# A change to a kernel

A Trainium2 kernel in raw Bass. Each change is traced through the code before it is run; then its result is given, and at the end why.

## The inputs

From the reference program:

~~~python
D_MODEL = 1024
BATCH = 1
SEQ = 256
DEPTH = 2
GRID_W = 64
CTX_LEN = 256
EPS = 1e-6
NEG_INF = -1e30
NA_HEADS = 8
NA_HEAD_DIM = 64
NA_WIDTH = NA_HEADS * NA_HEAD_DIM
NA_KH = 8
NA_KW = 16
SGU_GROUPS = 8
SGU_WIDTH = D_MODEL - NA_WIDTH
SGU_GROUP_DIM = SGU_WIDTH // SGU_GROUPS
SGU_CHUNK = 128
HYB_IN = 3 * NA_WIDTH + 2 * SGU_WIDTH
RET_HEADS = 8
RET_QK_DIM = D_MODEL // RET_HEADS
RET_V_DIM = 2 * RET_QK_DIM
RET_QK_WIDTH = RET_HEADS * RET_QK_DIM
RET_V_WIDTH = RET_HEADS * RET_V_DIM
RET_CHUNK = 128
RET_IN = 2 * RET_QK_WIDTH + 2 * RET_V_WIDTH
ROPE_BASE = 10000.0
D_FF = 2816
CONV_W = 3
N_EVEN = (DEPTH + 1) // 2
N_ODD = DEPTH // 2
N_META = 16
A_HEADS = 4
A_WIDTH = D_MODEL
A_HEAD_DIM = A_WIDTH // A_HEADS
A_CHUNK = 64
B_WIDTH = D_MODEL
B_BLOCKS = 8
B_BLOCK_DIM = B_WIDTH // B_BLOCKS
B_CONV = 4
LRU_C = 8.0
C_HEADS = D_MODEL // 128
C_QK_DIM = D_MODEL // (2 * C_HEADS)
C_V_DIM = 2 * C_QK_DIM
ROT_DIM = C_QK_DIM // 4
ROPE_THETA = 500000.0
Q_BLOCK = 128
def setup_inputs(seed=0):
    out = dict(first_inputs(seed))
    for name, value in second_inputs(seed + 1).items():
        if name != "x":
            out[name + "_2"] = value
    return out
def setup_inputs(seed=0):
    import zlib
    import numpy as np
    out = dict(_drawn_inputs(seed))
    spreads = {}
    factors = {'na_rpb': 21.572,
     'ffn_conv_b': 3.295,
     'lru_conv_b_2': 3.748,
     'lru_b_r_2': 64.0,
     'lru_b_i_2': 63.764,
     'c_lambda_2': 8.0,
     'c_subln_2': 3.688}
    for name, (base, spread) in spreads.items():
        noise = np.random.default_rng([zlib.crc32(name.encode()), seed]).standard_normal(out[name].shape)
        drawn = base * np.exp(spread * noise) if base else spread * noise
        out[name] = __import__('jax').numpy.asarray(drawn.astype(out[name].dtype))
    for name, factor in factors.items():
        out[name] = (out[name] * factor).astype(out[name].dtype)
    return out
~~~

## The kernel

This version passes the check below. Parts that the changes do not touch are left out, as marked.

~~~python
from contextlib import ExitStack
import math
import numpy as np
import concourse.bass as bass
from concourse import mybir
F32 = mybir.dt.float32
F32R = mybir.dt.float32r
ALU = mybir.AluOpType
ACT = mybir.ActivationFunctionType
AX = mybir.AxisListType
P = 128
D = 1024
DC = D // P
# ... lines 14 to 28 left out
    at, n = {}, 0
# ... lines 30 to 35 left out
        at[name] = n
# ... lines 37 to 44 left out
        self.cut = self.half * self.width // K
# ... lines 46 to 65 left out
def _number(projections):
    slot, tile, freed, before = 0, 0, {"act": 0, "dve": 0}, None
    for p in projections:
        p.slot0, p.tile0, p.freed0 = slot, tile, freed[p.freed_by]
        p.handover = (before, freed[before]) if before not in (None, p.freed_by) else None
        slot, tile = slot + p.n, tile + p.n * p.tiles
        freed[p.freed_by] += p.n
        before = p.freed_by
        p.last = False
# ... lines 75 to 90 left out
def each_slot(eng, p, body, peel=False, after=None):
    if after:
        for s in range(p.n):
            body(Step(p, None, s))
            after(s)
        return
    first = min(2, p.n) if p.peel or peel else 0
    pairs = (p.n - 1 - first) // 2
    if pairs < 2:
        pairs = 0
    for s in range(first):
        body(Step(p, None, s))
    if pairs:
        with eng.Fori(0, pairs) as i:
            for b in range(2):
                body(Step(p, i, first + b))
    for s in range(first + 2 * pairs, p.n):
        body(Step(p, None, s))
def stack_kernel(nc, t, out, layers):
    proj = _number(layers)
    ctx = ExitStack()
    with ctx:
        base = 16512
        def at(name, shape, offset, dt=F32):
            assert offset + 4 * int(np.prod(shape[1:])) <= 229344 - base, name
            return nc.alloc_sbuf_tensor_at(name, shape, dt, offset=base + offset)
        KB = 1024
# ... lines 118 to 121 left out
        HB = 4352 * 4
        h0 = 64 * KB
        c0 = h0 + 2 * HB
        at_const = [c0]
        def const(name, shape):
            t = at(name, shape, at_const[0])
            at_const[0] += (4 * int(np.prod(shape[1:])) + 31) // 32 * 32
            return t
        vec = const("vec", [P, NVEC])
        ident = const("ident", [P, P])
        ones = const("ones", [P, P])
        flip = const("flip", [P, P])
        swap_ret = const("swap_ret", [P, P])
        swap_c = const("swap_c", [P, P])
        head_sel = const("head_sel", [P, 4, P])
        one_row = const("one_row", [P, T2])
# ... lines 138 to 144 stand in the diff
        A = at_const[0]
        H_hi = {T1: at("Hhi512", [P, DC, T1], h0, F32R), SEQ: at("Hhi256", [P, 16, SEQ], h0, F32R),
                T2: at("Hhi272", [P, 16, T2], h0, F32R)}
        H_lo = {T1: at("Hlo512", [P, DC, T1], h0 + HB, F32R), SEQ: at("Hlo256", [P, 16, SEQ], h0 + HB, F32R),
                T2: at("Hlo272", [P, 16, T2], h0 + HB, F32R)}
# ... lines 150 to 153 left out
        root = at("root", [P, T1], nt0 + 6 * KB)
        rstd = at("rstd", [P, T1], nt0 + 8 * KB)
        nt = at("nt", [P, 2, T1], nt0 + 10 * KB)
# ... lines 157 to 163 stand in the diff
                T2: at("Flo272", [P, MLH, T2], A + 38 * KB, F32R)}
        cgu = at("cgu", [P, 2, 2, T1], A + 60 * KB)
        sg = at("sg", [P, 2, T1], A + 68 * KB)
# ... lines 167 to 169 left out
        u_sb = at("u_sb", [P, 4, T1], A + 8 * KB)
        v_sb = at("v_sb", [P, 4, 512], A + 16 * KB)
        k_sb = at("k_sb", [P, 4, T1], A + 24 * KB)
        q_sb = at("q_sb", [P, 4, T1], A + 32 * KB)
# ... lines 174 to 204 left out
        m0, m1 = h0 + 8 * 4 * T2, h0 + HB + 8 * 4 * T2
# ... lines 206 to 222 left out
        wk = ctx.enter_context(nc.psum_tensor("wk", [P, 4, 512], F32))
        acc = ctx.enter_context(nc.psum_tensor("acc", [P, 4, 512], F32))
        sems = {}
        def sem(name):
            sems[name] = ctx.enter_context(nc.semaphore(name))
            return sems[name]
# ... lines 229 to 244 left out
        def stream_weights(sp):
            for p in layers:
                src = t["w_" + p.name]
                def load(slot, r, value):
                    if value is not None:
                        sp.wait_ge(lo_done, 2 * value)
                    sp.dma_start(w_raw[:, r, 0:p.width], slot).then_inc(w_loaded[r], 16)
# ... lines 252 to 261 left out
        def split_hi(act, st):
# ... lines 263 to 269 left out
            for a, b in ((0, q.cut), (q.cut, q.width)):
                act.activation(w_hi[:, r, a:b], w_raw[:, r, a:b], ACT.Copy).then_inc(hi_done, 1)
# ... lines 272 to 280 left out
        def split_first(eng):
            q = layers[0]
            for i, (a, b) in enumerate(((0, q.cut), (q.cut, q.width))):
                if eng is nc.scalar:
                    eng.wait_ge(w_loaded[0], 16)
                    eng.activation(w_hi[:, 0, a:b], w_raw[:, 0, a:b], ACT.Copy).then_inc(hi_done, 1)
                else:
                    eng.wait_ge(hi_done, i + 1)
                    eng.tensor_tensor(w_lo[:, 0, a:b], w_raw[:, 0, a:b], w_hi[:, 0, a:b].bitcast(F32),
                                      ALU.subtract).then_inc(lo_done, 1)
        def project(pe, name, x_hi, x_lo, need=None, after=None):
# ... lines 292 to 294 left out
            def slot(st):
# ... lines 296 to 299 left out
                first = need is not None and st.i is None and st.b == 0
# ... lines 301 to 335 left out
        def load_biases(pool):
            rows = t["na_rpb"].tensor
            for s in range(2):
                for h in range(8):
                    src = bass.AP(rows, h * 465 + (5 - s) * 31 + 15 - 63, [[1, GRID_W], [31, 6], [1, GRID_W]])
# ... lines 341 to 346 left out
        def V(name, i=0, n=1):
            return vec[:, VEC[name] + i:VEC[name] + i + n]
        def Vd(name, i):
# ... lines 350 to 361 stand in the diff
                pool.dma_start(ada_ring[:, r, :], t["w_ada"][ADA_FIRST + r]).then_inc(ada_ring_loaded[r], 16)
# ... lines 363 to 443 stand in the diff
                for j in parts:
                    part, one = [(1, 1.0), (2, 0.0), (4, 1.0), (5, 0.0)][j]
                    ins = dve.scalar_tensor_tensor(gains[:, layer, j, s, :], mod[:, layer, 8 * part:8 * part + 8, s], one,
# ... lines 447 to 456 stand in the diff
        def ada_gain(layer, j):
            return lambda s, c: gains[:, layer, j, s, c:c + 1]
        def ada_shift(layer, part):
            return lambda s, c: mod[:, layer, 8 * part + c, s:s + 1]
        NORMS = [(T1, 0, BOTH, ada_gain(0, 0), ada_shift(0, 0)), (T1, 0, BOTH, ada_gain(0, 2), ada_shift(0, 3)),
                 (T1, 0, BOTH, ada_gain(1, 0), ada_shift(1, 0)), (SEQ, LAT, ONLY, ada_gain(1, 2), ada_shift(1, 3))]
        for name, i in [("norm_mix", 0), ("norm_mlp", 0), ("norm_mix", 8), ("norm_mlp", 8), ("norm_final", 0)]:
            NORMS.append((T2, X2, [(0, 0, T2)], lambda s, c, name=name, i=i: V(name, i + c), None))
# ... lines 465 to 471 left out
        def x_ready_for(eng, j, c):
# ... lines 473 to 476 left out
            else:
                p = proj[("ab_out1", "mlp0_out1", "c_out", "mlp1_out1")[j - 5]]
# ... lines 479 to 489 left out
        def act_norm(act, j, meanwhile=None):
            n, x0, groups, gain, shift = NORMS[j]
            if j == 0:
                act.wait_ge(s_vec, 16)
            for c in range(DC):
                x_ready_for(act, j, c)
                if c >= 2:
                    act.wait_ge(nsq_used, DC * j + c - 1)
                act.activation(sq[:, c % 2, 0:n], X[:, c, x0:x0 + n], ACT.Square).then_inc(nsq_ready, 1)
            act.wait_ge(nsq_used, DC * (j + 1))
            act.activation(root[:, 0:n], wk[:, 0, 0:n], ACT.Sqrt, bias=V("eps"), scale=1.0 / D).then_inc(root_ready, 1)
            if meanwhile:
                meanwhile()
            if j < 3:
                act.wait_ge(s_gain, j + 1)
            for c in range(DC):
                act.wait_ge(nt_ready, DC * j + c + 1)
                if c >= 2 and j != FINAL:
                    act.wait_ge(h_ready, DC * j + c - 1)
                if c >= 2 and j == FINAL:
                    act.wait_ge(s_out[c % 2], 16 * (c // 2))
                for i, (s, a, b) in enumerate(groups):
                    kw = {} if shift is None else {"bias": shift(s, c)}
                    ins = act.activation(n32[:, c % 2, a:b], nt[:, c % 2, a:b], ACT.Identity, scale=gain(s, c), **kw)
                ins.then_inc(n32_ready, 1)
                if j == FINAL:
                    continue
                act.wait_ge(n32_ready, DC * j + c + 1)
                act.activation(H_hi[n][:, c, 0:n], n32[:, c % 2, 0:n], ACT.Copy).then_inc(hhi_ready, 1)
        def dve_norm(dve, j, meanwhile=None):
            n, x0, groups, gain, shift = NORMS[j]
            dve.wait_ge(root_ready, j + 1)
            dve.reciprocal(rstd[:, 0:n], root[:, 0:n]).then_inc(rstd_ready, 1)
            if meanwhile:
                meanwhile()
            dve.wait_ge(rstd_ready, j + 1)
            def lo(c):
                dve.wait_ge(hhi_ready, DC * j + c + 1)
                dve.tensor_tensor(H_lo[n][:, c, 0:n], n32[:, c % 2, 0:n], H_hi[n][:, c, 0:n].bitcast(F32),
                                  ALU.subtract).then_inc(h_ready, 1)
            for c in range(DC):
                if c >= 2:
                    dve.wait_ge(n32_ready, DC * j + c - 1)
                dve.tensor_tensor(nt[:, c % 2, 0:n], X[:, c, x0:x0 + n], rstd[:, 0:n], ALU.mult).then_inc(nt_ready, 1)
                if c >= 1 and j != FINAL:
                    lo(c - 1)
            if j != FINAL:
                lo(DC - 1)
# ... lines 538 to 543 left out
        def dve_y(dve, name, add=None):
            p = proj[name]
            n = p.T
            def slot(st):
                split_lo(dve, st)
                for c in range(p.C):
# ... lines 550 to 552 left out
                    if add:
                        dve.wait_ge(freed["dve"], proj[add].freed0 + st.s + 1)
# ... lines 555 to 581 left out
        def pe_residual(pe, r):
            n = RES[r][0]
            pe.wait_ge(ysq_used, DC * (r + 1))
            pe.matmul(wk[:, 1, 0:n], ones[:, :], sq_acc[:, 0:n], start=True, stop=True).then_inc(ysum_ready, 1)
        def act_residual(act, r):
            n = RES[r][0]
            act.wait_ge(ysum_ready, r + 1)
            act.activation(root[:, 0:n], wk[:, 1, 0:n], ACT.Sqrt, bias=V("eps"), scale=1.0 / D).then_inc(yroot_ready, 1)
# ... lines 590 to 612 left out
        def act_ffn_in(act, layer, half):
            p = proj[ffn_name(layer, half, "in")]
            n, f0 = p.T, (2 * layer + half) * FFH
            def slot(st):
                split_hi(act, st)
                f, r = st.s + f0, st.parity()
                for c in range(2):
# ... lines 620 to 623 left out
                    act.activation(cgu[:, r, c, 0:n], acc_tile(p, r, c), ACT.Identity,
                                   bias=Vd("conv_b", m + layer * 44), scale=Vd("conv_w", m + (layer * 3 + 1) * 44))\
                        .then_inc(conv_mid, 1)
                act.wait_ge(conv_gate, f + 1)
                act.activation(sg[:, r, 0:n], cgu[:, r, 0, 0:n], ACT.Silu).then_inc(silu_done, 1)
            each_slot(act, p, slot)
        def dve_ffn_in(dve, layer, half):
# ... lines 631 to 634 left out
            def slot(st):
# ... lines 636 to 650 left out
        def pool_hidden(pool, p, f0, left, right, ready):
            n = p.T
            def slot(st):
# ... lines 654 to 676 left out
        def act_gelu(act, name, dst, func=ACT.Gelu_apprx_tanh, after=None):
            p = proj[name]
            def slot(st):
                split_hi(act, st)
                for c in range(2):
                    m = st.s * 2 + c
                    act.wait_ge(acc_ready, st.tile(c))
                    o = dst[:, m, 0:p.T] if st.i is None else dst[:, bass.ds(m, 1), 0:p.T]
                    ins = act.activation(o, acc_tile(p, st.parity(), c), func)
                    if c == 1:
                        ins.then_inc(freed["act"], 1)
            each_slot(act, p, slot, after=after)
        def dve_copy(dve, name, dst, m0=0, after=None):
            p = proj[name]
            def slot(st):
                split_lo(dve, st)
                for c in range(2):
                    m = st.s * 2 + (c + m0)
                    dve.wait_ge(acc_ready, st.tile(c))
                    o = dst[:, m, 0:p.T] if st.i is None else dst[:, bass.ds(m, 1), 0:p.T]
                    ins = dve.tensor_copy(o, acc_tile(p, st.parity(), c))
                    if c == 1:
                        ins.then_inc(freed["dve"], 1)
            each_slot(dve, p, slot, after=after)
        def dve_copy_tokens(dve, name, dst, after=None):
            p = proj[name]
            def slot(st):
                split_lo(dve, st)
                for j in range(2):
                    dve.wait_ge(acc_ready, st.tile(2 * j + 1))
                    o = dst[:, 2 * j:2 * j + 2, st.s * 256:st.s * 256 + 256] if st.i is None \
                        else dst[:, 2 * j:2 * j + 2, bass.ds(st.s * 256, 256)]
                    ins = dve.tensor_copy(o, acc[:, 2 * st.parity() + j, :].rearrange("p (c n) -> p c n", c=2))
                ins.then_inc(freed["dve"], 1)
            each_slot(dve, p, slot, after=after)
        def all_freed(eng, name):
            p = proj[name]
            eng.wait_ge(freed[p.freed_by], p.freed0 + p.n)
        sgu_sum, sgu_cent, sgu_sq, sgu_sqsum = sem("sgu_sum"), sem("sgu_centred"), sem("sgu_square"), sem("sgu_square_sum")
# ... lines 716 to 722 stand in the diff
            pe.wait_ge(s_const2, N_CONST2)
            all_freed(pe, "hyb_g")
# ... lines 725 to 737 stand in the diff
                for c in range(4):
                    mm = pe.transpose(turned(tt)[:, c * P:(c + 1) * P], g_sb[:, c, tt * P:(tt + 1) * P], ident[:, :])
                mm.then_inc(sgu_tr, 1)
            pe.wait_ge(sgu_copied, 4)
            for c in range(4):
# ... lines 743 to 746 left out
                for half in range(2):
                    g = 2 * c + half
                    for tt in range(4):
                        mm = pe.matmul(wk[64 * half:64 * half + 64, c % 2, tt * P:(tt + 1) * P],
                                       gT[:, tt, g * 64:(g + 1) * 64], sgu_w[:, g, :], start=True, stop=True)
                mm.then_inc(sgu_mixed, 1)
        def act_sgu(act):
            for c in range(4):
                act.wait_ge(sgu_cent, c + 1)
                if c >= 2:
                    act.wait_ge(sgu_sqsum, c - 1)
# ... lines 758 to 763 stand in the diff
            for c in range(4):
                act.wait_ge(sgu_gated, 2 * c + 2)
                act.activation(H_hi[T1][:, 4 + c, :], u_sb[:, c, :], ACT.Copy).then_inc(sgu_hi, 1)
        def dve_sgu(dve, link):
# ... lines 768 to 777 left out
            all_freed(dve, "hyb_u")
            dve.wait_ge(s_const2, N_CONST2)
            for c in range(4):
                dve.wait_ge(sgu_mixed, c + 1)
                bias = sgu_b[:, c, :].rearrange("p (a q) -> p a q", a=1).to_broadcast([P, 4, P])
                dve.tensor_tensor(sgu_t[:, c % 2, :].rearrange("p (n q) -> p n q", q=P),
                                  wk[:, c % 2, :].rearrange("p (n q) -> p n q", q=P), bias, ALU.add).then_inc(sgu_gated, 1)
                dve.wait_ge(sgu_gated, 2 * c + 1)
                dve.tensor_tensor(u_sb[:, c, :], u_sb[:, c, :], sgu_t[:, c % 2, :], ALU.mult).then_inc(sgu_gated, 1)
# ... lines 787 to 790 left out
        NU = 32
# ... lines 792 to 796 left out
        s_flip, s_flipped = sem("rpb_flip_ready"), sem("rpb_flipped")
        def pe_rpb(pe, first, last):
# ... lines 799 to 801 left out
            for b in range(first, last):
                if b >= 3:
                    pe.wait_ge(s_flipped, b - 2)
                pe.matmul(wk[:, b % 3, :], flip[:, :], flat[:, b * 512:(b + 1) * 512], start=True, stop=True)\
                    .then_inc(s_flip, 1)
        def act_rpb(act, first, last):
            flat = rpb[:, :, :, :].rearrange("p h j k -> p (h j k)")
            for b in range(first, last):
                act.wait_ge(s_flip, b + 1)
                act.activation(flat[:, b * 512:(b + 1) * 512], wk[:, b % 3, :], ACT.Copy).then_inc(s_flipped, 1)
        def pool_rpb(pool, link):
            pool.wait_ge(s_flipped, 6)
            for s in range(2):
# ... lines 815 to 818 left out
                ins = pool.affine_select(out=upper, in_=upper, compare_op=ALU.is_ge, fill=NEG, base=7 - 16,
                                         pattern=[[0, 48], [-1, 48]], channel_multiplier=1)
# ... lines 821 to 826 stand in the diff
                if u >= 2:
                    pe.wait_ge(at_scaled, u - 1)
                b = 64 * (h % 2)
                pe.matmul(acc[:, u % 2, 0:keys_of(u)], q_sb[b:b + 64, h // 2, tt * P:(tt + 1) * P],
                          k_sb[b:b + 64, h // 2, 0:keys_of(u)], start=True, stop=True).then_inc(at_s, 1)
            def turn(u):
# ... lines 833 to 835 left out
                for kt in range(keys_of(u) // P):
                    mm = pe.transpose(acc[:, 2 + u % 2, kt * P:(kt + 1) * P], s_sb[:, u % 3, kt * P:(kt + 1) * P], ident[:, :])
                mm.then_inc(at_tr, 1)
            def values(pair):
# ... lines 840 to 844 left out
                for kt in range(n):
                    mm = pe.matmul(wk[b:b + 64, pair % 2, 0:256], v_sb[:, kt, h * 64:h * 64 + 64], pT[:, pair % 2, kt, :],
# ... lines 847 to 851 left out
            for u in range(NU):
                if u + 2 < NU:
                    scores(u + 2)
# ... lines 855 to 862 stand in the diff
            def probs(u):
                act.wait_ge(at_max, u + 1)
# ... lines 865 to 868 left out
                act.activation(s, s, ACT.Exp, bias=tiny[:, m:m + 1], accum_out=tiny[:, m + 1:m + 2]).then_inc(at_exp, 1)
            def copy(u):
# ... lines 871 to 874 left out
                act.activation(pT[:, pair % 2, 0:n, (u % 2) * P:(u % 2) * P + P],
                               acc[:, 2 + u % 2, 0:n * P].rearrange("p (k q) -> p k q", q=P), ACT.Copy).then_inc(at_pt, 1)
            def hi(pair):
                act.wait_ge(at_o, pair + 1)
                h, x = pair // 2, (pair % 2) * CTX
                b = 64 * (h % 2)
                act.activation(H_hi[T1][b:b + 64, h // 2, x:x + 256], wk[b:b + 64, pair % 2, 0:256], ACT.Copy)\
# ... lines 882 to 891 stand in the diff
            hi(NU // 2 - 1)
        def dve_attn(dve, link):
            dve.wait_ge(s_rpb, 1)
            def scale(u):
                h, tt, s = u // 4, u % 4, s_sb[:, u % 3, :]
# ... lines 897 to 899 left out
                ins = dve.tensor_scalar(s[:, 0:CTX], acc[:, u % 2, 0:CTX], 0.125, None, ALU.mult)
                if tt >= 2:
                    j = 2 - 2 * (tt - 2)
                    for b in (0, 64):
                        ins = dve.scalar_tensor_tensor(
                            s[b:b + 64, CTX:T1], acc[b:b + 64, u % 2, CTX:T1], 0.125,
# ... lines 906 to 1013 left out
        def act_ret(act):
            def decay(h):
# ... lines 1016 to 1022 left out
                for kt in range(2):
                    act.activation(d[:, kt, :], dist[:, :], ACT.Exp, scale=V("decay", h), bias=tiny[:, B1 + 8 * kt + h:B1 + 8 * kt + h + 1])
                    act.activation(r_e[:, kt, :], dist[:, :], ACT.Exp, scale=tiny[:, NDEC + h:NDEC + h + 1],
                                   bias=tiny[:, B2 + 8 * kt + h:B2 + 8 * kt + h + 1])
                act.wait_ge(r_arg, 2 * h + 2)
                act.activation(d[:, 2:4, :], d[:, 2:4, :], ACT.Exp).then_inc(r_exp, 1)
            def copy(h):
                act.wait_ge(r_o, h + 1)
                act.activation(ro[:, h, :, :], wk[:, h % 2, :].rearrange("p (c n) -> p c n", c=2), ACT.Copy).then_inc(r_oc, 1)
            def root_of(h):
# ... lines 1033 to 1035 left out
                act.activation(r_rs[:, 0, :], wk[:, 3, 0:256], ACT.Sqrt, bias=V("eps"), scale=1.0 / 256).then_inc(r_root, 1)
# ... lines 1037 to 1041 left out
            def hi(h):
                act.wait_ge(r_mixed, 2 * h + 2)
                act.activation(H_hi[SEQ][:, 2 * h:2 * h + 2, :], r_mix[:, :, :], ACT.Copy).then_inc(r_hi, 1)
# ... lines 1045 to 1074 left out
        def dve_ret(dve):
            def arg(h):
# ... lines 1077 to 1079 left out
                dve.tensor_scalar(d, r_dist[:, 0, :, :], V("decay", h), None, ALU.mult).then_inc(r_arg, 1)
# ... lines 1081 to 1129 left out
        def act_mlp_in(act, layer, half):
            p = proj[f"mlp{layer}_in{half}"]
            g0 = (2 * layer + half) * p.n
            def slot(st):
# ... lines 1134 to 1143 left out
        def pool_mlp_in(pool, layer, half):
            p = proj[f"mlp{layer}_in{half}"]
            g0 = (2 * layer + half) * p.n
            def slot(st):
# ... lines 1148 to 1161 left out
        def dve_add(dve, name, after=None, meanwhile={}):
            p = proj[name]
            def slot(st):
# ... lines 1165 to 1167 left out
                for c in range(p.C):
# ... lines 1169 to 1171 left out
                    if after and c == 0:
                        dve.wait_ge(freed["dve"], proj[after].freed0 + st.s + 1)
# ... lines 1174 to 1201 left out
        AT = 64
# ... lines 1203 to 1276 left out
        def act_turn_values(act, vT, g0, banks, turns, which=range(6)):
            for i in which:
                (t0, n), half = TILES2[i // 2], i % 2
                act.wait_ge(s_vt, g0 + i + 1)
                act.activation(vT[0:n, i // 2, half * 512:half * 512 + 512], banks[0:n, 4 - turns + i % turns, :],
                               ACT.Copy).then_inc(s_vtc, 1)
# ... lines 1283 to 1325 left out
        def act_mlstm(act):
            act.wait_ge(s_aTc, 2)
            for h in range(MH):
                act.wait_ge(m_b, h + 1)
                for st, (t0, n) in enumerate(TILES2):
                    if h >= 1:
                        act.wait_ge(m_pt, 3 * (h - 1) + st + 1)
                    act.activation(m_Dk[0:n, st, t0:T2], wk[0:n, 0, t0:T2], ACT.Exp, scale=-1.0,
                                   bias=tiny[0:n, AT + 4 * st + h:AT + 4 * st + h + 1]).then_inc(m_D, 1)
# ... lines 1335 to 1338 left out
                act.activation(m_ad[:, :], acc[:, 3, 0:T2], ACT.Abs).then_inc(m_e, 1)
# ... lines 1340 to 1342 left out
                act.activation(m_rt[:, 0, :], acc[:, 3, 0:T2], ACT.Sqrt, bias=V("eps"), scale=1.0 / 256).then_inc(m_root, 1)
                act.wait_ge(m_out, 2 * h + 2)
                act.activation(H_hi[T2][:, 2 * h:2 * h + 2, :], m_h[:, :, :], ACT.Copy).then_inc(m_hi, 1)
# ... lines 1346 to 1389 left out
        def pe_lru(pe):
            for i in range(16):
# ... lines 1392 to 1395 left out
                pe.matmul(acc[:, i % 3, 0:T2], lru_w[:, which, c, :], XC[:, c, :], start=True, stop=True).then_inc(l_gate, 1)
        def act_lru(act):
            for i in range(16):
                c, which = i // 2, i % 2
                act.wait_ge(l_gate, i + 1)
                act.activation((R, I)[which][:, c, :], acc[:, i % 3, 0:T2], ACT.Sigmoid,
                               bias=V("lru_b_i" if which else "lru_b_r", c)).then_inc(l_act, 1)
# ... lines 1403 to 1414 left out
            act.activation(H_hi[T2][:, 8:16, :], XC[:, :, :], ACT.Copy).then_inc(l_hi, 1)
# ... lines 1416 to 1467 left out
        def pe_diff(pe):
# ... lines 1469 to 1498 left out
            def total(h):
                pe.wait_ge(c_sq, 2 * h + 2)
                pe.matmul(wk[:, 2 + h % 2, 0:T2], ones[:, :], csq[:, h % 2, :], start=True, stop=True).then_inc(c_var, 1)
# ... lines 1502 to 1512 left out
        def act_diff(act):
# ... lines 1514 to 1537 left out
            def square(h):
# ... lines 1539 to 1541 left out
                act.activation(co[:, h % 2, :], wk[:, 2 + h % 2, 0:T2], ACT.Copy).then_inc(c_sq, 1)
                act.activation(csq[:, h % 2, :], wk[:, 2 + h % 2, 0:T2], ACT.Square).then_inc(c_sq, 1)
            def root_of(h):
# ... lines 1545 to 1547 left out
                act.activation(crt[:, 0, :], wk[:, 2 + h % 2, 0:T2], ACT.Sqrt, bias=V("eps"), scale=1.0 / P).then_inc(c_root, 1)
            def hi(h):
                act.wait_ge(c_fin, 2 * h + 2)
                act.activation(H_hi[T2][:, h, :], co[:, h % 2, :], ACT.Copy).then_inc(c_hi, 1)
# ... lines 1552 to 1562 left out
        def dve_diff(dve, link):
# ... lines 1564 to 1571 left out
            def scale(w):
# ... lines 1573 to 1579 left out
                dve.scalar_tensor_tensor(s, acc[0:n, b:b + 2, 0:keys], 0.125, mask, ALU.mult, ALU.add).then_inc(c_scaled, 1)
# ... lines 1581 to 1610 left out
                    finish((w - 9) // 3)
                if w % 3 == 1 and w >= 10:
                    lo((w - 10) // 3)
# ... lines 1614 to 1621 stand in the diff
            dve_y(dve, ffn_name(layer, 0, "out"))
            dve_ffn_in(dve, layer, 1)
            dve_y(dve, ffn_name(layer, 1, "out"), add=ffn_name(layer, 0, "out"))
# ... lines 1625 to 1637 stand in the diff
                sp.wait_ge(n32_ready, DC * FINAL + c + 1)
                sp.dma_start(out[:, c, :], n32[:, c % 2, META:T2]).then_inc(s_out[c % 2], 16)
            for s in s_out:
                sp.wait_ge(s, 16 * DC // 2)
# ... lines 1642 to 1644 left out
        def _(sp):
            load_ada_first(sp)
            stream_weights(sp)
            store_out(sp)
        @block.scalar
# ... lines 1650 to 1666 stand in the diff
            for name in ("ret_k", "ret_v", "ret_q"):
                act_plain(act, name)
            act_gelu(act, "ret_g", rg, ACT.Silu)
# ... lines 1670 to 1672 left out
            act_norm(act, 3)
            act_ffn(act, 1, 3)
            act_norm(act, 4)
            act_plain(act, "ab_if")
            act_gates(act)
            act_plain(act, "ab_qk")
            act_plain(act, "ab_v")
            act_gelu(act, "ab_o", og, ACT.Sigmoid, after=lambda s: act_turn_values(act, vT, 0, wk, 2, TURNS[s]))
            act_plain(act, "ab_xb")
            act_gelu(act, "ab_gate", gate)
            act_mlstm(act)
            act_lru(act)
            act_plain(act, "ab_out1")
            act_norm(act, 5)
            act_mlp(act, 0)
            act_norm(act, 6)
            for name in ("c_q", "c_k", "c_v"):
                act_plain(act, name)
            act_diff(act)
            act_plain(act, "c_out")
            act_norm(act, 7)
            act_mlp(act, 1)
            act_norm(act, 8)
# ... lines 1696 to 1707 stand in the diff
            dve_residual(dve, 0)
            dve_norm(dve, 1)
            dve_ffn(dve, 0, 1)
            dve_norm(dve, 2, meanwhile=lambda: dve_mod_rest(dve, link, 1))
            dve_copy(dve, "ret_k", rk)
            dve_copy_tokens(dve, "ret_v", rv, after=lambda s: dve_rope(dve, rope_items(), [s], SEQ, rope_ret, r_rope, 0))
            dve_decays(dve)
            dve_copy(dve, "ret_q", rq)
            dve_plain(dve, "ret_g", after=lambda s: dve_rope(dve, rope_items(), [RH + s], SEQ, rope_ret, r_rope, 0))
# ... lines 1717 to 1719 left out
            dve_norm(dve, 3)
            dve_ffn(dve, 1, 3)
            dve_norm(dve, 4)
            dve_gates(dve, link)
            dve_copy(dve, "ab_qk", qk)
            dve_copy(dve, "ab_v", vF, after=lambda s: dve_gate_logs(dve, link, s))
            dve_plain(dve, "ab_o", after=lambda s: dve_gate_sums(dve, link, s))
            dve_copy(dve, "ab_xb", xb)
            dve_plain(dve, "ab_gate", after=lambda s: dve_lru_rate(dve, link) if s == 1 else None)
# ... lines 1729 to 1731 left out
            dve_add(dve, "ab_out1", after="ab_out0")
            dve_norm(dve, 5)
            dve_mlp(dve, 0)
            dve_norm(dve, 6)
            dve_copy(dve, "c_q", cq)
            dve_copy(dve, "c_k", ck, after=lambda s: dve_rope(dve, c_items(), (2 * s, 2 * s + 1), T2, rope_c, c_rope, 16))
            dve_copy(dve, "c_v", cvF, after=lambda s: dve_rope(dve, c_items(), (8 + 2 * s, 9 + 2 * s), T2, rope_c, c_rope, 16))
            dve_diff(dve, link)
            dve_add(dve, "c_out")
            dve_norm(dve, 7)
            dve_mlp(dve, 1)
            dve_norm(dve, 8)
        @block.gpsimd
        def _(pool):
            link = chain(pool, "pool")
            load_biases(pool)
            load_late_constants(pool)
            pool_rpb(pool, link)
# ... lines 1750 to 1756 stand in the diff
            pool_ffn(pool, 1, 3)
            load_second(pool)
            pool_mlstm(pool)
# ... lines 1760 to 1764 left out
        def _(pe):
            pe_norm(pe, 0)
            pe_ada_first(pe)
            pe_rpb(pe, 0, 3)
# ... lines 1769 to 1784 stand in the diff
            project(pe, "ret_k", *hyb, need=h_need(pe, 2))
            all_freed(pe, "ret_k")
            project(pe, "ret_v", *hyb, after=lambda s: pe_rope(pe, rope_items(), [s], SEQ, swap_ret, 0))
            project(pe, "ret_q", *ret)
            all_freed(pe, "ret_q")
            project(pe, "ret_g", *ret, after=lambda s: pe_rope(pe, rope_items(), [RH + s], SEQ, swap_ret, 0))
# ... lines 1791 to 1802 left out
            project(pe, "ab_o", *second, after=lambda s: pe_turn_values(pe, vF, 0, wk, 2, TURNS[s]))
# ... lines 1804 to 1824 left out
def _slots(w, cols=256):
    rows, m = w.shape
    return np.ascontiguousarray(w.reshape(rows // P, P, m // cols, cols).transpose(2, 1, 0, 3)
                                .reshape(m // cols, P, rows // P * cols))
def _chunks(v):
    return np.ascontiguousarray(v.reshape(-1, P).T)
def _packed(a):
    cols = np.zeros((P, NVEC), np.float32)
    def put(name, block):
        cols[:block.shape[0], VEC[name]:VEC[name] + block.shape[1]] = block
    both = np.stack([a["c"][0], a["c_ctx"]])
    put("c", both.reshape(2, DC, P).transpose(2, 1, 0).reshape(P, 2 * DC))
    for name, v in [("norm_g", a["norm_g"]), ("ada_b", a["ada_b"]), ("conv_w", a["ffn_conv_w"]), ("conv_b", a["ffn_conv_b"]),
# ... lines 1838 to 1840 left out
                    ("lru_lam", a["lru_lambda_2"]), ("subln", a["c_subln_2"])]:
        put(name, _chunks(v))
    put("decay", np.broadcast_to(a["ret_log_decay"].reshape(1, 16), (P, 16)))
# ... lines 1844 to 1849 stand in the diff
    for i, j in pairs:
        m[j, i] = -1.0
        m[i, j] = 1.0
    return m
def _constants():
    c = {"ident": np.eye(P, dtype=np.float32), "ones": np.ones((P, P), np.float32), "one_row": np.ones((P, T2), np.float32)}
    flip = np.zeros((P, P), np.float32)
    flip[np.arange(P), np.concatenate([np.arange(64)[::-1], 64 + np.arange(64)[::-1]])] = 1.0
# ... lines 1858 to 1860 left out
    sel = np.zeros((P, 4, P), np.float32)
# ... lines 1862 to 1864 left out
    tok = np.arange(SEQ)
    inv = (np.float32(10000.0) ** (-np.arange(32, dtype=np.float32) / np.float32(32))).astype(np.float32)
    ang = np.concatenate([(tok // GRID_W).astype(np.float32)[:, None] * inv, (tok % GRID_W).astype(np.float32)[:, None] * inv], -1)
    ang = np.concatenate([ang, ang], -1).T
    c["rope_ret"] = np.stack([np.cos(ang), np.sin(ang)], 1).astype(np.float32)
    inv2 = (np.float32(500000.0) ** (-np.arange(0, 16, 2, dtype=np.float32) / np.float32(16))).astype(np.float32)
# ... lines 1871 to 1933 left out
~~~

## The check

Each version is built for the chip and then run in the instruction-level simulator with its race detector on. The run must end, and the outputs must be finite and agree with the reference within bounds. A version can fail by a data race, a semaphore race, a deadlock, NaN or inf, wrong values, a read of memory that it has not written, or a refusal by the build. The simulator fills memory that was never written with NaN and refuses most reads of bytes that still belong to an earlier tile.

## Change 1, to the kernel above

~~~diff
--- before.py
+++ after.py
@@ -138,7 +138,6 @@
         rope_ret = const("rope_ret", [P, 2, SEQ])
         rope_c = const("rope_c", [P, 2, T2])
         dist = const("dist", [P, SEQ])
-        cvec = const("cvec", [P, DC, 2])
         mod = const("mod", [P, 2, 48, 2])
         gains = const("gains", [P, 2, 4, 2, DC])
         tiny = const("tiny", [P, 96])
@@ -157,7 +156,8 @@
         n32 = at("n32", [P, 2, T1], nt0 + 14 * KB)
         ada_first = [at("ada_first0", [P, 4, SLOT], A), at("ada_first1", [P, 4, SLOT], h0)]
         ada_ring = at("ada_ring", [P, 2, SLOT], nt0 + 18 * KB)
-        ada_sums = [at("ada_sums0", [P, 4, 2, 256], A + 32 * KB), at("ada_sums1", [P, 2, 2, 256], A + 58 * KB)]
+        ada_rows = [at("ada_rows0", [P, 2, 256], A + 32 * KB), at("ada_rows1", [P, 1, 256], h0 + 16 * KB)]
+        cvec = at("cvec", [P, DC, 32], h0 + HB + 16 * KB)
         F_hi = {T1: at("Fhi512", [P, FFH, T1], A + 16 * KB, F32R), SEQ: at("Fhi256", [P, FFH, SEQ], A + 16 * KB, F32R),
                 T2: at("Fhi272", [P, MLH, T2], A + 16 * KB, F32R)}
         F_lo = {T1: at("Flo512", [P, FFH, T1], A + 38 * KB, F32R), SEQ: at("Flo256", [P, FFH, SEQ], A + 38 * KB, F32R),
@@ -350,12 +350,12 @@
             return vec[:, bass.ds(i + VEC[name], 1)]
         ADA_FIRST, ADA_SLOTS = 8, 24
         s_cvec, s_gain, s_mod = sem("cvec_ready"), sem("gains_ready"), sem("mod_taken")
-        ada_loaded, ada_ring_loaded = [sem("ada_first_loaded0"), sem("ada_first_loaded1")], \
-            [sem("ada_ring_loaded0"), sem("ada_ring_loaded1")]
-        ada_done, ada_used = sem("ada_first_done"), sem("ada_ring_used")
+        ada_loaded = [sem(f"ada_first_loaded{i}") for i in range(4)]
+        ada_ring_loaded = [sem("ada_ring_loaded0"), sem("ada_ring_loaded1")]
+        ada_used, ada_staged, ada_done = sem("ada_slot_used"), sem("ada_rows_staged"), sem("ada_columns_done")
         def load_ada_first(sp):
             for s in range(ADA_FIRST):
-                sp.dma_start(ada_first[s // 4][:, s % 4, :], t["w_ada"][s]).then_inc(ada_loaded[s // 4], 16)
+                sp.dma_start(ada_first[s // 4][:, s % 4, :], t["w_ada"][s]).then_inc(ada_loaded[s // 2], 16)
         def load_ada_ring(pool):
             pool.wait_ge(s_flip, 6)
             for r in range(2):
@@ -363,81 +363,81 @@
         def load_ada_pairs(pool, first, last):
             with pool.Fori(0, (last - first) // 2) as i:
                 for r in range(2):
-                    pool.wait_ge(ada_used, 2 * i + (first - 1 + r))
+                    pool.wait_ge(ada_used, 2 * i + (ADA_FIRST + first - 1 + r))
                     pool.dma_start(ada_ring[:, r, :], t["w_ada"][bass.ds(2 * i + (ADA_FIRST + first + r), 1), :, :]
                                    .rearrange("a p n -> p (a n)")).then_inc(ada_ring_loaded[r], 16)
+        def dve_c(dve):
+            dve.memset(cvec[:, :, :], 0.0).then_inc(s_czero, 1)
         def act_c(act):
             act.wait_ge(s_vec, 16)
-            act.activation(cvec[:, :, :], V("c", 0, 16).rearrange("p (k s) -> p k s", s=2), ACT.Silu).then_inc(s_cvec, 1)
-        def ada_products(pe, w, bank, m):
+            act.wait_ge(s_czero, 1)
+            act.activation(cvec[:, :, 0:2], V("c", 0, 16).rearrange("p (k s) -> p k s", s=2), ACT.Silu).then_inc(s_cvec, 1)
+        s_czero = sem("cvec_zeroed")
+        def ada_rows_of(s):
+            return ada_rows[0][:, s % 2, :] if s < ADA_FIRST else ada_rows[1][:, 0, :]
+        def ada_bank(s):
+            return 2 - s % 2 if s < ADA_FIRST else 2
+        def ada_back(s):
+            return s - 1 if s < ADA_FIRST else s
+        def pe_ada_products(pe, s):
+            if s < ADA_FIRST:
+                w = ada_first[s // 4][:, s % 4, :]
+                if s == 0:
+                    pe.wait_ge(s_cvec, 1)
+                if s % 2 == 0:
+                    pe.wait_ge(ada_loaded[s // 2], 2 * 16)
+            else:
+                g = s - ADA_FIRST
+                w = ada_ring[:, g % 2, :]
+                pe.wait_ge(ada_ring_loaded[g % 2], 16 * (g // 2 + 1))
+                if g == 0:
+                    pe.wait_ge(s_flipped, 6)
+            if ada_back(s) > 0:
+                pe.wait_ge(ada_staged, ada_back(s))
             for k in range(DC):
-                mm = pe.matmul(wk[:, bank, 2 * m:2 * m + 2], w[:, (2 * k + m % 2) * P:(2 * k + m % 2 + 1) * P],
-                               cvec[:, k, :], start=k == 0, stop=k == DC - 1)
-            return mm
-        ADA_DVE = 8
-        ada_mac = sem("ada_chunk_added")
-        def ada_sum(j):
-            return ada_sums[0][:, j, :, :] if j < 4 else ada_sums[1][:, j % 2, :, :]
-        def dve_ada(dve, j):
-            if j == 0:
-                dve.wait_ge(s_cvec, 1)
-                dve.wait_ge(ada_loaded[1], 4 * 16)
-            if j >= 4:
-                g = j - 4
-                dve.wait_ge(ada_ring_loaded[g % 2], 16 * (g // 2 + 1))
-                if g >= 2:
-                    dve.wait_ge(ada_used, g - 1)
-            w = ada_first[1][:, j, :] if j < 4 else ada_ring[:, j % 2, :]
-            for k in range(DC):
-                for s in range(2):
-                    o, x, c = ada_sum(j)[:, s, :], w[:, k * 256:(k + 1) * 256], cvec[:, k, s:s + 1]
-                    if k == 0:
-                        dve.tensor_scalar(o, x, c, None, ALU.mult).then_inc(ada_mac, 1)
-                    else:
-                        dve.wait_ge(ada_mac, 16 * j + 2 * k + s - 1)
-                        dve.scalar_tensor_tensor(o, x, c, o, ALU.mult, ALU.add).then_inc(ada_mac, 1)
-        def pe_ada_sum(pe, j):
-            m = 8 + 2 * j if j < 4 else 16 + 2 * (j - 4)
-            if j == 4:
-                pe.wait_ge(s_mod, 1)
-            pe.wait_ge(ada_mac, 16 * (j + 1))
+                b = 32 * (k % 4)
+                mm = pe.matmul(wk[b:b + 32, ada_bank(s), 0:256], cvec[:, k, :], w[:, k * 256:(k + 1) * 256],
+                               start=k < 4, stop=k >= 4)
+            mm.then_inc(ada_used, 1)
+        def act_ada(act, first, last):
+            for s in range(first, last):
+                act.wait_ge(ada_used, s + 1)
+                if ada_back(s) > 0:
+                    act.wait_ge(ada_done, ada_back(s))
+                act.activation(ada_rows_of(s), wk[:, ada_bank(s), 0:256], ACT.Copy).then_inc(ada_staged, 1)
+        def pe_ada_columns(pe, s):
+            pe.wait_ge(ada_staged, s + 1)
+            if s in (ADA_FIRST, ADA_SLOTS):
+                pe.wait_ge(s_mod, 1 if s == ADA_FIRST else 2)
             for c in range(2):
-                for s in range(2):
-                    mm = pe.matmul(wk[:, 3, 2 * (m + c) + s:2 * (m + c) + s + 1], ada_sum(j)[:, s, c * P:(c + 1) * P],
-                                   ones[:, 0:1], start=True, stop=True)
-            if j >= 4:
-                mm.then_inc(ada_used, 1)
-            if j == 3:
-                mm.then_inc(ada_done, 1)
+                m = 2 * s + c
+                mm = pe.matmul(wk[:, 3, 2 * m:2 * m + 2], ada_rows_of(s)[:, c * P:(c + 1) * P], V("pad", 0, 2),
+                               start=True, stop=True)
+            mm.then_inc(ada_done, 1)
         def pe_ada_first(pe):
-            pe.wait_ge(s_cvec, 1)
-            pe.wait_ge(ada_loaded[0], 4 * 16)
-            for s in range(4):
-                for c in range(2):
-                    ada_products(pe, ada_first[0][:, s, :], 3, 2 * s + c)
-            for j in range(4):
-                pe_ada_sum(pe, j)
+            for s in range(ADA_FIRST + 1):
+                if s < ADA_FIRST:
+                    pe_ada_products(pe, s)
+                if s >= 1:
+                    pe_ada_columns(pe, s - 1)
         def pe_ada_ring(pe, first, last):
-            for e in range(first, last):
-                g = e // 2
-                if e % 2 == 0:
-                    pe.wait_ge(ada_ring_loaded[g % 2], 16 * (g // 2 + 1))
-                m = e + 2 * ADA_FIRST
-                mm = ada_products(pe, ada_ring[:, g % 2, :], 3 if m < 48 else 2, m % 48)
-                if e % 2 == 1:
-                    mm.then_inc(ada_used, 1)
-        def act_plain(act, name, meanwhile={}):
+            for s in range(ADA_FIRST + first, ADA_FIRST + last):
+                pe_ada_products(pe, s)
+                if s > ADA_FIRST:
+                    pe_ada_columns(pe, s - 1)
+        def act_plain(act, name, meanwhile={}, after=None):
             def slot(st):
                 split_hi(act, st)
                 if meanwhile:
                     meanwhile[st.s]()
-            each_slot(act, proj[name], slot)
+            each_slot(act, proj[name], slot, after=after)
         def dve_plain(dve, name, after=None):
             each_slot(dve, proj[name], lambda st: split_lo(dve, st), after=after)
         def dve_mod(dve, link, layer, m0, m1, parts):
             n = m1 - m0
             bias = V("ada_b", layer * 48 + m0, n).rearrange("p (m s) -> p m s", s=1).to_broadcast([P, n, 2])
-            dve.tensor_tensor(mod[:, layer, m0:m1, :], wk[:, 3 - layer, 2 * m0:2 * m1].rearrange("p (m s) -> p m s", s=2), bias,
+            a = 96 * layer
+            dve.tensor_tensor(mod[:, layer, m0:m1, :], wk[:, 3, a + 2 * m0:a + 2 * m1].rearrange("p (m s) -> p m s", s=2), bias,
                               ALU.add).then_inc(s_mod, 1)
             dve.wait_ge(s_mod, {(0, 0): 1, (0, 16): 2, (1, 0): 3}[layer, m0])
             for s in range(2):
@@ -447,10 +447,10 @@
                                                    V("norm_g", layer * 32 + j * 8, 8), ALU.add, ALU.mult)
             ins.then_inc(s_gain, 1)
         def dve_mod_first(dve, link):
-            dve.wait_ge(ada_done, 1)
+            dve.wait_ge(ada_done, ADA_FIRST)
             dve_mod(dve, link, 0, 0, 16, [0])
         def dve_mod_rest(dve, link, layer):
-            dve.wait_ge(ada_used, (ADA_SLOTS - ADA_FIRST) + layer * ADA_SLOTS)
+            dve.wait_ge(ada_done, (1 + layer) * ADA_SLOTS)
             dve_mod(dve, link, layer, 16 * (1 - layer), 48, [1, 2, 3] if layer == 0 else [0, 1, 2, 3])
         BOTH = [(1, 0, CTX), (0, CTX, T1)]
         ONLY = [(0, 0, SEQ)]
@@ -716,7 +716,7 @@
         sgu_root, sgu_norm, sgu_tr, sgu_copied = sem("sgu_root"), sem("sgu_normed"), sem("sgu_transposed"), sem("sgu_copied")
         sgu_mixed, sgu_gated, sgu_hi, sgu_lo = sem("sgu_mixed"), sem("sgu_gated"), sem("sgu_hi"), sem("sgu_lo")
         def turned(tt):
-            return wk[:, 2, :] if tt % 2 == 0 else acc[:, 0, :]
+            return acc[:, tt % 2, :]
         def pe_sgu(pe):
             for name in ("hyb_k", "hyb_q", "hyb_v"):
                 all_freed(pe, name)
@@ -725,13 +725,12 @@
             for c in range(4):
                 mm = pe.matmul(wk[:, 0, :], ones[:, :], g_sb[:, c, :], start=c == 0, stop=c == 3)
             mm.then_inc(sgu_sum, 1)
-            pe_ada_ring(pe, 16, 20)
             for c in range(4):
                 pe.wait_ge(sgu_sq, c + 1)
                 pe.matmul(wk[:, 1, :], ones[:, :], sgu_t[:, c % 2, :], start=c == 0, stop=c == 3).then_inc(sgu_sqsum, 1)
             for tt in range(4):
                 if tt == 0:
-                    pe_ada_ring(pe, 20, 24)
+                    pe_ada_ring(pe, 8, 12)
                     pe.wait_ge(sgu_norm, 4)
                 if tt >= 2:
                     pe.wait_ge(sgu_copied, tt - 1)
@@ -758,6 +757,7 @@
                 act.activation(sgu_t[:, c % 2, :], g_sb[:, c, :], ACT.Square).then_inc(sgu_sq, 1)
             act.wait_ge(sgu_sqsum, 4)
             act.activation(sgu_r[:, 0, :], wk[:, 1, :], ACT.Sqrt, bias=V("eps"), scale=1.0 / 512).then_inc(sgu_root, 1)
+            act_ada(act, ADA_FIRST + 8, ADA_FIRST + 12)
             for tt in range(4):
                 act.wait_ge(sgu_tr, tt + 1)
                 act.activation(gT[:, tt, :], turned(tt), ACT.Copy).then_inc(sgu_copied, 1)
@@ -821,6 +821,8 @@
                 if s == 0:
                     link(ins)
             ins.then_inc(s_rpb, 1)
+        def ada_at(u):
+            return 12 + 5 * u // 8, 12 + 5 * (u + 1) // 8
         def pe_attn(pe):
             def scores(u):
                 h, tt = u // 4, u % 4
@@ -855,8 +857,7 @@
                 turn(u)
                 if u % 2 == 0 and u >= 4:
                     values(u // 2 - 2)
-                e0, e1 = 24 + 5 * u // 4, 24 + 5 * (u + 1) // 4
-                pe_ada_ring(pe, e0, e1)
+                pe_ada_ring(pe, *ada_at(u))
             values(NU // 2 - 2)
             values(NU // 2 - 1)
         def act_attn(act):
@@ -882,10 +883,13 @@
                     .then_inc(at_hi, 1)
             for u in range(NU):
                 probs(u)
+                if u >= 1:
+                    act_ada(act, *(ADA_FIRST + g for g in ada_at(u - 1)))
                 if u >= 2:
                     copy(u - 2)
                 if u % 2 == 1 and u >= 5:
                     hi((u - 5) // 2)
+            act_ada(act, *(ADA_FIRST + g for g in ada_at(NU - 1)))
             copy(NU - 2)
             copy(NU - 1)
             hi(NU // 2 - 2)
@@ -1614,8 +1618,12 @@
         def act_ffn(act, layer, r):
             act_ffn_in(act, layer, 0)
             act_plain(act, ffn_name(layer, 0, "out"))
+            if layer == 0:
+                act_ada(act, ADA_FIRST + 36, ADA_FIRST + 38)
             act_ffn_in(act, layer, 1)
             act_y_squares(act, ffn_name(layer, 1, "out"), r)
+            if layer == 0:
+                act_ada(act, ADA_FIRST + 38, ADA_FIRST + 40)
             act_residual(act, r)
         def dve_ffn(dve, layer, r):
             dve_ffn_in(dve, layer, 0)
@@ -1625,13 +1633,18 @@
             dve_residual(dve, r)
         def pool_ffn(pool, layer, r):
             pool_ffn_in(pool, layer, 0)
+            if layer == 0:
+                load_ada_pairs(pool, 38, 40)
             pool_ffn_in(pool, layer, 1)
             pool_y_sum(pool, r)
         def pe_ffn_halves(pe, layer, j):
             pe_ffn(pe, layer, 0, j)
+            if layer == 0:
+                pe_ada_ring(pe, 36, 38)
             pe_ffn(pe, layer, 1, j)
             if layer == 0:
-                pe_ada_ring(pe, 76, 80)
+                pe_ada_ring(pe, 38, 40)
+                pe_ada_columns(pe, 2 * ADA_SLOTS - 1)
             pe_residual(pe, j)
         def store_out(sp):
             for c in range(DC):
@@ -1650,17 +1663,19 @@
         def _(act):
             load_constants(act)
             act_c(act)
-            act_norm(act, 0, meanwhile=lambda: split_first(act))
+            act_norm(act, 0, meanwhile=lambda: (split_first(act), act_ada(act, 0, ADA_FIRST)))
             act_rpb(act, 0, 3)
             act_gelu(act, "hyb_g", g_sb)
             act_rpb(act, 3, 6)
-            act_gelu(act, "hyb_u", u_sb)
-            for name in ("hyb_v", "hyb_k", "hyb_q"):
-                act_plain(act, name)
+            act_gelu(act, "hyb_u", u_sb, after=lambda s: act_ada(act, ADA_FIRST + s, ADA_FIRST + s + 1))
+            for i, name in enumerate(("hyb_v", "hyb_k", "hyb_q")):
+                act_plain(act, name, after=lambda s, i=i: act_ada(act, ADA_FIRST + 2 * i + s + 2, ADA_FIRST + 2 * i + s + 3))
             act_sgu(act)
             act_attn(act)
             act_y_squares(act, "hyb_out", 0)
+            act_ada(act, ADA_FIRST + 32, ADA_FIRST + 34)
             act_residual(act, 0)
+            act_ada(act, ADA_FIRST + 34, ADA_FIRST + 36)
             act_norm(act, 1)
             act_ffn(act, 0, 1)
             act_norm(act, 2)
@@ -1696,12 +1711,13 @@
         @block.vector
         def _(dve):
             link = chain(dve, "dve")
-            dve_norm(dve, 0, meanwhile=lambda: (split_first(dve), [dve_ada(dve, j) for j in range(4)], dve_mod_first(dve, link)))
-            dve_plain(dve, "hyb_g", after=lambda s: dve_ada(dve, 4) if s == 1 else None)
-            dve_plain(dve, "hyb_u", after=lambda s: dve_ada(dve, 5 + s))
-            dve_copy_tokens(dve, "hyb_v", v_sb, after=lambda s: dve_ada(dve, 7 + s))
-            dve_copy(dve, "hyb_k", k_sb, after=lambda s: dve_ada(dve, 9 + s))
-            dve_copy(dve, "hyb_q", q_sb, after=lambda s: dve_ada(dve, 11) if s == 0 else None)
+            dve_c(dve)
+            dve_norm(dve, 0, meanwhile=lambda: (split_first(dve), dve_mod_first(dve, link)))
+            dve_plain(dve, "hyb_g")
+            dve_plain(dve, "hyb_u")
+            dve_copy_tokens(dve, "hyb_v", v_sb)
+            dve_copy(dve, "hyb_k", k_sb)
+            dve_copy(dve, "hyb_q", q_sb)
             dve_sgu(dve, link)
             dve_attn(dve, link)
             dve_y(dve, "hyb_out")
@@ -1750,7 +1766,7 @@
             load_ada_ring(pool)
             load_ada_pairs(pool, 2, 34)
             pool_y_sum(pool, 0)
-            load_ada_pairs(pool, 34, 40)
+            load_ada_pairs(pool, 34, 38)
             pool_ffn(pool, 0, 1)
             pool_ret(pool)
             pool_y_sum(pool, 2)
@@ -1769,16 +1785,15 @@
             hyb = (lambda k: H_hi[T1][:, k, :], lambda k: H_lo[T1][:, k, :])
             for i, name in enumerate(("hyb_g", "hyb_u", "hyb_v", "hyb_k", "hyb_q")):
                 project(pe, name, *hyb, need=h_need(pe, 0) if i == 0 else None,
-                        after=(lambda s, i=i: pe_ada_sum(pe, 2 + 2 * i + s)) if i else
+                        after=(lambda s, i=i: pe_ada_ring(pe, 2 * i - 2 + s, 2 * i - 1 + s)) if i else
                         lambda s: pe_rpb(pe, 3, 6) if s == 0 else None)
             pe_sgu(pe)
             pe_attn(pe)
             project(pe, "hyb_out", *hyb, need=lambda k: pe.wait_ge(at_lo, NU // 2) if k < 4 else pe.wait_ge(sgu_lo, k - 3))
-            pe_ada_ring(pe, 64, 68)
+            pe_ada_ring(pe, 32, 34)
             pe_residual(pe, 0)
-            pe_ada_ring(pe, 68, 72)
+            pe_ada_ring(pe, 34, 36)
             pe_norm(pe, 1)
-            pe_ada_ring(pe, 72, 76)
             pe_ffn_halves(pe, 0, 1)
             pe_norm(pe, 2)
             ret = (lambda k: H_hi[T1][:, k, LAT:T1], lambda k: H_lo[T1][:, k, LAT:T1])
@@ -1844,6 +1859,10 @@
     put("lambda", np.broadcast_to(a["c_lambda_2"].reshape(1, 256), (P, 256)))
     put("if_bias", a["ab_if_bias_2"].reshape(2, 4).T)
     put("eps", np.full((P, 1), EPS, np.float32))
+    rows = np.zeros((P, 2), np.float32)
+    for j in range(4):
+        rows[32 * j, 0] = rows[32 * j + 1, 1] = 1.0
+    put("pad", rows)
     return cols
 def _swap(pairs):
     m = np.zeros((P, P), np.float32)
~~~

### Trace

1. Hunks in order.
 - `cvec` leaves the constants and becomes [P, DC, 32] at h0+HB+16K. `ada_sums` becomes `ada_rows0` [P,2,256] at A+32K and `ada_rows1` [P,1,256] at h0+16K.
 - Semaphores: four `ada_loaded`, plus `ada_staged`, `s_czero` and a new meaning for `ada_done`; `ada_mac` goes.
 - Products go to wk banks 1 and 2, ACT stages them, and columns go to wk bank 3 using `V("pad", 0, 2)`.
 - `dve_mod` reads bank 3 for both layers, at `a = 96 * layer`, and waits on `ada_done`.
 - `turned` moves to acc banks 0 and 1.
 - SGU, attention, FFN, residual and projection code gain `act_ada` and `pe_ada_ring` calls. Pool loads split 34–38 and 38–40. `_packed` fills "pad".

2. Addresses. HB = 4352*4 = 17408 = 17 KiB. `cvec` is 8*32*4 = 1024 B, h0+33K to h0+34K, ending exactly at c0. H_lo[T1] is 8*512*4 = 16K, ending at h0+33K. With eight 256-column k blocks, a slot is 8K, so `ada_first1` covers h0 to h0+32K and misses `cvec`. `ada_rows1` covers h0+16K to h0+17K, past H_hi[T1] but inside `ada_first1`. Its first write is s=8, after `ada_used` 9, and the PE has read slots 4–7 by then. `ada_first0` ends at A+32K, where `ada_rows0` starts. `q_sb` overwrites `ada_rows0` only after DVE passed `ada_done` 8. H_lo[T2], which covers `cvec`, comes after layer 0 and its last product. No overlap is live in the printed lines.

3. Who writes cvec's 32 columns? `dve.memset(cvec[:, :, :], 0.0).then_inc(s_czero, 1)` covers all; ACT waits `s_czero` and writes 0:2; PE waits `s_cvec` at s=0. Nothing is unwritten. The pad operand is in `vec`; ACT waited `s_vec` before incrementing `s_cvec`, so the PE is ordered behind that DMA.

4. Product arithmetic. lhsT is [128,32], rhs [128,256], output `wk[b:b+32, bank, 0:256]`, b = 32*(k%4). k=0..3 start and k=4..7 accumulate on quadrants 0,32,64,96. The Trainium skill's PSUM page gives the zero region as bank × written quadrants, so start at k=1 does not clear quadrant 0. Rows 32j and 32j+1 hold partial sums; others are 0. The columns matmul sums p with pad[32j,0]=1 and pad[32j+1,1]=1, giving both conditions. Is "pad" in VEC with two columns? The VEC table is left out and unchanged, so this stays unseen. Output columns for s=47: m=95, 190:192, within one bank. Layer 1 starts at m=48, column 96, matching `a`.

5. First slots. s=0 uses bank 2, s=1 bank 1. s=2 waits `ada_staged` 1 (s=0 read). s=7 waits 6 (s=5 read). ACT at s=2 waits `ada_done` 1, so row buffer 0 has been read. Loads: two DMAs per semaphore, waited at 32, the full total. The last call, columns(7), waits staged 8, so `pe_rpb` may reuse banks 1 and 2. Bank 0's Sqrt read precedes that staging on ACT's FIFO.

6. H_hi writes in norm 0 lie over `ada_first1`. ACT runs `act_ada(act, 0, ADA_FIRST)` inside meanwhile, waiting `ada_used` 8, before any H_hi write; H_lo follows `hhi_ready`. Closed.

7. Ring slots during hyb. PE i=1..4 gives g = 0..7; ACT gives 0,1 for u and 2..7 for v,k,q: same order. s=8 waits staged 8 and `s_flipped` 6, so bank 2's flip block is read. s=9: PE issues product after staged 9, then columns(8). ACT at s=9 waits used 10 and done 9; PE supplies both. Pool for g waits used 8+g-1, which is product g-2: right for a two-slot ring.

8. SGU. g=8..11 on PE before `sgu_norm`, s=16..19 on ACT after `sgu_root`, whose inputs PE issued earlier. DVE needs only root for norm. `turned(2)` in acc 0 waits copied 1, and `sgu_copied` 4 precedes attention scores in acc 0. Hyb v, k and q are freed before; u's slots were reused by v. Closed.

9. Attention. `ada_at(0)` = 12,12; `ada_at(1)` = 12,13; `ada_at(31)` = 31,32. ACT takes unit u-1's slots after probs(u); PE issues them at the end of unit u-1, and its turn(u-1) needs probs(u-1). values(u'/2-2) needs copy(u'-3), issued by ACT earlier. No cycle between PE and ACT.

10. Bank 3 against DVE. Columns(8) waits `s_mod` 1. Columns(24) waits `s_mod` 2, a new wait inside attention: it is reached with g=17, at u=9 (5*10//8 = 6). DVE's `dve_mod_rest` for layer 0 waits `ada_done` 24, from columns(23), issued with g=16 at u=7. Does DVE make that call in time? It must come before DVE needs scores(12). The call is not in the printed block list, where only `dve_norm(dve, 2, ...)` has the layer 1 call, so it sits in left-out lines, presumably of `dve_attn`. A call after the loop would be a deadlock; one around unit 8 is fine. The printed lines do not decide.

11. Tail. PE 32–34 before residual 0, 34–36 after it, 36–38 between FFN halves, 38–40 after half 1, then columns(47). ACT: 40–42, 42–44, 44–46, 46–48 at matching places. Pool: 34–38 after y_sum 0, its last load waiting product 35; 38–40 after half 0's hidden work, waiting products 36 and 37, issued before PE's half 1. `ada_done` reaches 48, what `dve_mod_rest(1)` waits for. Visible norm and residual work uses wk banks 0 and 1, leaving bank 3's columns intact.

12. Operands. Start partitions 0/32/64/96 are legal column tiles by the Trainium skill's TensorE page; memset writes SBUF; ACT may read PSUM. Net semaphores rise by three.

13. Weighing. No fault appears in the visible lines. The riskiest new access is the columns write into bank 3 beside DVE's read, which `pe.wait_ge(s_mod, 1 if s == ADA_FIRST else 2)` orders; its cost is the deadlock risk of step 10, resting on an unseen call site. The forecast is a pass, with deadlock as the main alternative.

Verdict before the run: it passes the check (chance of passing: 68 in 100).

### Result

The version passed the check. It also gave the right result on a Trainium2 chip.

## Why change 1 passed

A near version deadlocked:

~~~text
DeadlockException: Deadlock detected!
simulate(): machine quiescent with 42 timeline(s) still parked — deadlock:
  core 0 I-10036: parked on SemWait { wait: SyncWait { sync_type: semaphore, id: 125, ant_name: Some("ada_rows_staged"), wait_mode: sem_ge_imm, wait_value: Some(17), wait_reg: None }, receive_overhead_ns: 29 }
  core 0 I-1434: parked on SemWait { wait: SyncWait { sync_type: semaphore, id: 156, ant_name: Some("sgu_square_sum"), wait_mode: sem_ge_imm, wait_value: Some(1), wait_reg: None }, receive_overhead_ns: 8 }
[cut]
~~~

From that version to this one:

~~~diff
--- before.py
+++ after.py
@@ -726,5 +726,4 @@
                 mm = pe.matmul(wk[:, 0, :], ones[:, :], g_sb[:, c, :], start=c == 0, stop=c == 3)
             mm.then_inc(sgu_sum, 1)
-            pe_ada_ring(pe, 8, 10)
             for c in range(4):
                 pe.wait_ge(sgu_sq, c + 1)
@@ -732,5 +731,5 @@
             for tt in range(4):
                 if tt == 0:
-                    pe_ada_ring(pe, 10, 12)
+                    pe_ada_ring(pe, 8, 12)
                     pe.wait_ge(sgu_norm, 4)
                 if tt >= 2:
@@ -757,8 +756,7 @@
                     act.wait_ge(sgu_sqsum, c - 1)
                 act.activation(sgu_t[:, c % 2, :], g_sb[:, c, :], ACT.Square).then_inc(sgu_sq, 1)
-            act_ada(act, ADA_FIRST + 8, ADA_FIRST + 10)
             act.wait_ge(sgu_sqsum, 4)
             act.activation(sgu_r[:, 0, :], wk[:, 1, :], ACT.Sqrt, bias=V("eps"), scale=1.0 / 512).then_inc(sgu_root, 1)
-            act_ada(act, ADA_FIRST + 10, ADA_FIRST + 12)
+            act_ada(act, ADA_FIRST + 8, ADA_FIRST + 12)
             for tt in range(4):
                 act.wait_ge(sgu_tr, tt + 1)
~~~

The SGU section is where the order could most easily have broken. ACT's square loop contains `act.wait_ge(sgu_sqsum, c - 1)` for c >= 2, and only the PE's bank 1 matmuls increment `sgu_sqsum`. The near version put `pe_ada_ring(pe, 8, 10)` before those matmuls. Its second slot, s = 17, waits for `ada_staged` 17 because `ada_back(17)` is 17. That increment comes from ACT's `act_ada` for s = 16, which stood after the square loop. So the PE waited for ACT past the loop, while ACT at c = 2 waited for `sgu_sqsum` 1, which the parked PE had not issued. The message names exactly these two waits, `ada_rows_staged` 17 and `sgu_square_sum` 1.

Here the PE issues all four sum matmuls first, and `pe_ada_ring(pe, 8, 12)` follows at tt == 0. ACT can finish its squares, pass `act.wait_ge(sgu_sqsum, 4)`, issue the root and then stage slots 16 to 19, while the waits inside the PE's `pe_ada_ring(pe, 8, 12)` need nothing that ACT issues after those slots.

The deciding rule, from the code and confirmed by the message, is that each engine's stream stops at its first unmet wait, so two streams must not each hold the other's increment behind it. The pass on the chip agrees.

The trace in hindsight. Step 8 decided it: it puts the PE's g = 8..11 before `sgu_norm` and ACT's s = 16..19 after `sgu_root`, "whose inputs PE issued earlier". It did not walk the square loop's `sgu_sqsum` waits, the very waits that parked the near version, and step 13 ranked the bank 3 columns as riskiest instead.

Recounted: `ada_at(9)` is 17, 18, `ada_at(7)` is 16, 17, and the semaphores go from seven to ten.

Step 4 rested on the left-out `VEC` table and step 10 on the left-out call of `dve_mod_rest` for layer 0. Step 9's claim about `turn` also leans on left-out waits. The pass settles that the pad operand works and that the call site does not deadlock. Where that call stands remains unprinted.

To carry over. When work that alternates between two engines is inserted into another exchange between the same engines, walk both streams and check that each increment a new wait needs is issued before any wait for an increment that the stalled engine holds behind that new wait, including waits inside loops such as the one at c = 2 here.
